# A change to a kernel

A Trainium2 kernel in raw Bass. Each change is traced through the code before it is run; then its result is given, and at the end why.

## The inputs

From the reference program:

~~~python
D_MODEL = 1024
BATCH = 1
SEQ = 512
DEPTH = 1
CHUNK = 64
N_MIXERS = 3
N_LAYERS_A = len(range(0, DEPTH, N_MIXERS))
N_LAYERS_B = len(range(1, DEPTH, N_MIXERS))
N_LAYERS_C = len(range(2, DEPTH, N_MIXERS))
RMS_EPS = 1e-6
D_FF = 4 * D_MODEL
CONV_W = 4
GDN_DK = 128
GDN_DV = 128
GDN_HEADS = D_MODEL // GDN_DK
GDN_QK = GDN_HEADS * GDN_DK
GDN_V = GDN_HEADS * GDN_DV
GDN_CONV_CH = 2 * GDN_QK + GDN_V
GDN_IN = GDN_CONV_CH + GDN_V + 2 * GDN_HEADS
S5_GROUP = 16
S5_GROUPS = D_MODEL // S5_GROUP
S5_STATE = 64
M2_INNER = 2 * D_MODEL
M2_HEAD_DIM = 64
M2_HEADS = M2_INNER // M2_HEAD_DIM
M2_GROUPS = 8
M2_HPG = M2_HEADS // M2_GROUPS
M2_STATE = 128
M2_BC = M2_GROUPS * M2_STATE
M2_CONV_CH = M2_INNER + 2 * M2_BC
M2_IN = M2_INNER + M2_CONV_CH + M2_HEADS
HEAD_DIM = 64
CONV_HEADS = 4
ATTN_HEADS = 8
SGU_HEADS = 4
CONV_W_2 = CONV_HEADS * HEAD_DIM
ATTN_W = ATTN_HEADS * HEAD_DIM
SGU_W = SGU_HEADS * HEAD_DIM
D_MIX = CONV_W_2 + ATTN_W + SGU_W
CONV_WIDTH = 3
def setup_inputs(seed=0):
    out = dict(first_inputs(seed))
    for name, value in second_inputs(seed + 1).items():
        if name != "x":
            out[name + "_2"] = value
    return out
def setup_inputs(seed=0):
    import zlib
    import numpy as np
    out = dict(_drawn_inputs(seed))
    spreads = {}
    factors = {'norm_mlp_g': 2.73,
     'gdn_o_norm_g': 3.709,
     'q_norm_g_2': 5.472,
     'k_norm_g_2': 7.43,
     'sgu_norm_g_2': 6.456,
     'sgu_b_2': 4.743,
     'norm3_g_2': 35.703}
    for name, (base, spread) in spreads.items():
        noise = np.random.default_rng([zlib.crc32(name.encode()), seed]).standard_normal(out[name].shape)
        drawn = base * np.exp(spread * noise) if base else spread * noise
        out[name] = __import__('jax').numpy.asarray(drawn.astype(out[name].dtype))
    for name, factor in factors.items():
        out[name] = (out[name] * factor).astype(out[name].dtype)
    return out
~~~

## The kernel

This version passes the check below. Parts that the changes do not touch are left out, as marked.

~~~python
from contextlib import ExitStack
import numpy as np
import concourse.bass as bass
from concourse import mybir
ACT = mybir.ActivationFunctionType
ALU = mybir.AluOpType
F32 = mybir.dt.float32
F32R = mybir.dt.float32r
BF16 = mybir.dt.bfloat16
P = 128
T = 512
D = 1024
KT = D // P
H = 8
# ... lines 15 to 24 left out
U_OUT1 = 4 * H
U_FF1 = U_OUT1 + KT
# ... lines 27 to 45 left out
class Unit:
    def __init__(self, const, reg=0, per=0):
        if isinstance(reg, int):
            const, reg, per = const + reg * per, 0, 0
        assert per % 4 == 0
        self.const, self.reg, self.per = const, reg, per
    def plus(self, n):
        return Unit(self.const + n, self.reg, self.per)
    def number(self, n=0):
        return self.const + n if self.per == 0 else self.reg * self.per + (self.const + n)
    def half(self, n=0):
        return self.const // 2 + n if self.per == 0 else self.reg * (self.per // 2) + (self.const // 2 + n)
    def known_below(self, n):
        return self.per == 0 and self.const < n
def build(nc, a, out):
    ctx = ExitStack()
    with ctx:
# ... lines 63 to 70 left out
        yh, yl = sb("yh", [P, KT, T], F32R), sb("yl", [P, KT, T], F32R)
# ... lines 72 to 93 left out
        kc, qc, vc, sk, sq = W(0), W(1), W(2), W(3), W(4)
# ... lines 95 to 100 left out
        tab5 = tabs.rearrange("p (x h) -> p x h", h=H)
# ... lines 102 to 104 left out
        cwall = par[:, PC["conv_w"][0]:PC["conv_w"][1]].rearrange("p (x h) -> p x h", h=H)
# ... lines 106 to 108 left out
        rows = nc.dram_tensor("rows", (2, C, H, P), F32, kind="Internal").ap()
# ... lines 110 to 116 left out
        rows_in, cur_done, conv_st = sem("rows_in"), sem("cur_done"), sem("conv_steps")
        silu_d, ksq_d, kss_mm, kln, krs, kqn = (sem("silu_done"), sem("kq_squared"), sem("kq_sums"), sem("kq_ln"),
# ... lines 119 to 128 left out
        osq_d, oss_d, oln, ors, o1_d, yb_d, yh_d, yl_d = (sem("o_squared"), sem("o_sums"), sem("o_ln"), sem("o_rstd"),
# ... lines 130 to 156 left out
        ph, pl = yh[:, 0:2, :], yl[:, 0:2, :]
# ... lines 158 to 177 left out
        def split_hi(act, u):
            act.wait_ge(w_in[u.const % 2], u.half(1) * 16)
            if not u.known_below(4):
                act.wait_ge(unit_done, u.number(-3))
            nc.scalar.activation(wh[u.const % 4][:], raw[u.const % 2][:], ACT.Copy).then_inc(hi_done, 1)
        def split_lo(dve, u):
            dve.wait_ge(hi_done, u.number(1))
            if not u.known_below(4):
                dve.wait_ge(unit_done, u.number(-3))
            nc.vector.tensor_tensor(wl[u.const % 4][:], raw[u.const % 2][:], wh[u.const % 4][:].bitcast(F32),
                                    ALU.subtract).then_inc(lo_done, 1)
        def unit_steps(pe, u, mh, ml, gate=None):
            b, s = u.const % 2, u.const % 4
            pe.wait_ge(lo_done, u.number(1))
            if not u.known_below(2):
                pe.wait_ge(evac[b], u.half())
            for k in range(KT):
                if gate is not None:
                    gate(k)
                hi, lo = ch(wh[s], k), ch(wl[s], k)
                nc.tensor.matmul(acc[b][:], hi, mh[:, k, :], start=(k == 0), stop=False)
                nc.tensor.matmul(acc[b][:], hi, ml[:, k, :], start=False, stop=False)
                mm = nc.tensor.matmul(acc[b][:], lo, mh[:, k, :], start=False, stop=(k == KT - 1))
                if k == KT - 1:
                    mm.then_inc(unit_done, 1)
                yield
        def run_unit(pe, u, mh, ml, gate=None):
            for _ in unit_steps(pe, u, mh, ml, gate):
                pass
        @block.sync
        def _(sp):
# ... lines 209 to 217 left out
            load_units(sp, 2, U_OUT1 + 2)
            sp.wait_ge(m_d, H * LEVELS)
            sp.dma_start(cst[:], a["cst2"]).then_inc(s_cst, 16)
            load_units(sp, U_OUT1 + 2, U_FF1)
            sp.wait_ge(o_d, H)
# ... lines 223 to 255 left out
        def pe_head_steps(pe, i):
            b = i - 1
            def first():
# ... lines 259 to 270 left out
                pe.wait_ge(silu_d, i * 4 - 1)
                for c in range(C):
                    last = nc.tensor.transpose(ch(ps[3], c), ch(vc, c), ident)
# ... lines 274 to 300 left out
                    last.then_inc(xt_d, 1)
                return step
            def w():
                pe.wait_ge(tt_d, i * LEVELS)
                for c in range(C):
                    last = nc.tensor.matmul(ch(ps[1], c), ch(kb, c), ch(TT, c), start=True, stop=True)
                last.then_inc(w_d, 1)
            def v(c):
                def step():
                    if c == 0:
                        pe.wait_ge(vb_d, i)
                    nc_ = nc.tensor
                    last = nc_.matmul(ch(ps[3], c), ch(TT, c), ch(vb, c), start=True, stop=(c == 0))
                    if c > 0:
                        if c == 1:
                            pe.wait_ge(nw_d, i)
                        pe.wait_ge(s_d, b * 3 + c)
                        last = nc_.matmul(ch(ps[3], c), ch(nw, c), S, start=False, stop=True)
                    last.then_inc(v_d, 1)
                    if c > 0:
                        if c == 1:
                            pe.wait_ge(qd_d, i)
                        nc_.matmul(ch(ps[5], c), S, ch(qd, c), start=True, stop=False)
                return step
            def os(c):
                def step():
                    pe.wait_ge(vn_d, b * 4 + c + 1)
                    if c < C - 1:
                        nc.tensor.matmul(ps[4][:, 0:P], ch(kd, c), ch(vn, c), start=True, stop=True).then_inc(su_d, 1)
                    if c == 0 and (not isinstance(i, int) or i > 1):
                        pe.wait_ge(o1_d, b)
                    last = nc.tensor.matmul(ch(ps[5], c), ch(vn, c), ch(qkd, c), start=(c == 0), stop=True)
                    if c == C - 1:
                        last.then_inc(o_d, 1)
                return step
            def norm():
                pe.wait_ge(osq_d, i)
                nc.tensor.matmul(ps[0][:], ones, osq, start=True, stop=True).then_inc(oss_d, 1)
            return ([first, level1] + [s for n in range(1, 7) for s in (x(n), tx(n))]
                    + [w] + [s for c in range(C) for s in (v(c), os(c))] + [norm])
        def pe_kq_norm(pe, i, n):
            if n == 0 and (not isinstance(i, int) or i > 0):
                pe.wait_ge(nw_d, i)
# ... lines 344 to 357 stand in the diff
                    if project:
                        for _ in range(FILL[at]):
# ... lines 360 to 365 stand in the diff
                    if n % KT == 0:
                        gates[n // KT]()
                    next(todo)
                    if n == 4 * KT - 2:
                        pe_kq_norm(pe, i, 0)
                        pe_kq_norm(pe, i, 1)
            if project:
                for _ in todo:
                    pass
        def pe_mlp(pe, base, g, x0, first):
            for n in range(KT):
                u = Unit(base + n, g, 16)
                if first and n == 0:
                    def gate(k):
                        pe.wait_ge(xl_done, x0 + k + 1)
                    run_unit(pe, u, xh, xl, gate)
                    rstd_mm(pe, x0 + KT)
                else:
                    run_unit(pe, u, xh, xl)
            for n in range(KT):
                u = Unit(base + KT + n, g, 16)
                gate = None
                if n == 0:
                    def gate(k):
                        pe.wait_ge(yl_done, hid_count(base, g) + k + 1)
                run_unit(pe, u, yh, yl, gate)
        def hid_count(base, g):
            return (0 if base == U_FF1 else FF_GROUPS * KT) + g * KT
        def rstd_mm(pe, sums):
            pe.wait_ge(accs_t, sums)
            nc.tensor.matmul(ps[0][:], ones, accb, start=True, stop=True).then_inc(rs_mm, 1)
        accb, rstd = W(27), W(28)
        yl_done = sem("hidden_split")
        hid_sq, hid_h = sem("hidden_squared"), sem("hidden_hi")
        def pe_pair_steps(pe, i):
            b = i - 1
            past = not isinstance(i, int) or i > 1
            def vtok():
                u = Unit(U_ATT - 4 + 2, i, 4)
                pe.wait_ge(evac[u.const % 2], u.half(1))
                pe.wait_ge(qk_ln, i * 2)
                for c in range(C):
                    last = nc.tensor.transpose(ch(ps[4], c), ch(vr, c), ident)
                last.then_inc(vt_mm, 1)
            def scores(n):
                rows_ = slice(HD * n, HD * (n + 1))
                def step():
# ... lines 413 to 416 left out
                    for kb, (z, at, _) in enumerate(ZAT):
                        nc.tensor.matmul(ps[z][:, at:at + T - kb * P], ch(kn, kb)[rows_, :], qn[rows_, kb * P:],
                                         start=(kb < 3), stop=False, skip_group_check=True)
                    for kb, (z, at, _) in enumerate(ZAT):
                        last = nc.tensor.matmul(ps[z][:, at:at + P], ident, negm, start=False, stop=False,
# ... lines 422 to 424 left out
            def suffix(n):
                def step():
                    pe.wait_ge(sp_d, b * 2 + n + 1)
                    for kb, (z, at, _) in enumerate(ZAT):
                        for k2 in range(kb, C):
                            at2, w2 = ZAT[k2][2], T - k2 * P
                            last = nc.tensor.matmul(ps[z][:, at + (k2 - kb) * P:at + T - kb * P],
# ... lines 432 to 435 left out
            def attend(n):
                def step():
# ... lines 438 to 442 left out
                    for kb, (_, _, at) in enumerate(ZAT):
                        last = nc.tensor.matmul(ps[3][HD * n:HD * (n + 1), kb * P:], ch(vt, kb)[:, HD * n:HD * (n + 1)],
                                                aw[:, at:at + T - kb * P], start=(kb == 0), stop=(kb == C - 1))
# ... lines 446 to 469 left out
        def pe_att(pe, i, head, project):
            normed = not (isinstance(i, int) and i == PAIRS)
            if not head:
# ... lines 473 to 481 left out
                run_unit(pe, Unit(U_ATT), xh, xl, gate)
                run_unit(pe, Unit(U_ATT + 1), xh, xl)
                run_unit(pe, Unit(U_ATT + 2), xh, xl)
                pe_qk_sum(pe, i, 0)
                pe_qk_sum(pe, i, 1)
                run_unit(pe, Unit(U_ATT + 3), xh, xl)
                return
            def units():
                for n in range(4):
                    yield from unit_steps(pe, Unit(U_ATT + n, i, 4), xh, xl)
            todo, done = units(), 0
            for at, step in enumerate(pe_pair_steps(pe, i)):
                step()
                for _ in range(ATT_FILL[at]):
                    next(todo)
# ... lines 497 to 499 left out
            for _ in todo:
                pass
        def pe_conv_sgu(pe):
            for t in range(2):
                pe.wait_ge(sg_sq, t + 1)
                nc.tensor.matmul(ps[5 - t][:], blk, (qs, ks)[t], start=True, stop=True).then_inc(sg_sum, 1)
            run_unit(pe, Unit(U_CONV + 4), xh, xl)
            for t in range(2):
                pe.wait_ge(sg_n, t + 1)
                for c in range(C):
                    last = nc.tensor.transpose(ch(ps[t], c), ch((qn, kn)[t], c), ident)
                last.then_inc(sg_tr, 1)
            last_unit = unit_steps(pe, Unit(U_CONV + 5), xh, xl)
            for _ in range(KT // 2):
                next(last_unit)
            pe.wait_ge(al_d, PAIRS)
            pe.wait_ge(sg_w, 1)
            for t in range(2):
                pe.wait_ge(sg_cp[t], 1)
                for n in range(2):
                    for c in range(C):
                        last = nc.tensor.matmul(ps[2 + t][HD * n:HD * (n + 1), c * P:(c + 1) * P],
                                                ch(vtok[t], c)[:, HD * n:HD * (n + 1)], ch(wsT, 2 * t + n),
                                                start=True, stop=True)
                last.then_inc(sg_mm, 1)
            for _ in last_unit:
                pass
        def mixed_gate(k):
            if k < 2:
                nc.tensor.wait_ge(y_lo, k + 1)
            elif k == 2:
                nc.tensor.wait_ge(al_d, PAIRS)
            elif k >= 6:
                nc.tensor.wait_ge(y_lo, k - 3)
        def pe_final(pe):
            for n in range(KT):
                def gate(k):
                    pe.wait_ge(xl_done, 4 * KT + k + 1)
                run_unit(pe, Unit(U_GATE + n), xh, xl, gate if n == 0 else None)
                if n == 0:
                    rstd_mm(pe, 5 * KT)
        @block.tensor
        def _(pe):
            pe.wait_ge(s_par, 32)
            rstd_mm(pe, KT)
            pe.wait_ge(xl_done, KT)
            pe_gdn(pe, 0, False, True)
# ... lines 547 to 558 stand in the diff
            pe_att(pe, 0, False, True)
            pe_att(pe, 1, True, True)
            with pe.Fori(2, PAIRS) as i:
                pe_att(pe, i, True, True)
            pe_att(pe, PAIRS, True, True)
            pe_conv_sgu(pe)
            for n in range(KT):
                run_unit(pe, Unit(U_OUT2 + n), yh, yl, mixed_gate if n == 0 else None)
            pe_mlp(pe, U_FF2, 0, 3 * KT, True)
            with pe.Fori(1, FF_GROUPS) as g:
                pe_mlp(pe, U_FF2, g, 0, False)
            pe_final(pe)
        def act_rstd(act, n, src, dst, scale, bias=0.0):
            act.wait_ge(rs_mm, n)
            nc.scalar.activation(dst, src, ACT.Ln, scale=scale, bias=EPS).then_inc(lnd, 1)
            act.wait_ge(lnd, n)
            nc.scalar.activation(dst, dst, ACT.Exp, scale=-0.5).then_inc(rst, 1)
        def act_silu(act, i, n, buf):
            nc.scalar.activation(buf, buf, ACT.Silu).then_inc(silu_d, 1)
        def act_gate_steps(act):
            def s1():
                act.wait_ge(g_dve, 4)
                nc.scalar.activation(small[:, 64:96], small[:, 0:32], ACT.Abs).then_inc(g_act, 1)
                act.wait_ge(g_act, 2)
                nc.scalar.activation(small[:, 64:96], small[:, 64:96], ACT.Exp, scale=-1.0).then_inc(g_act, 1)
                act.wait_ge(g_act, 3)
                nc.scalar.activation(small[:, 64:96], small[:, 64:96], ACT.Ln, bias=1.0).then_inc(g_act, 1)
                nc.scalar.activation(small[:, 128:160], small[:, 32:64], ACT.Exp, scale=-1.0).then_inc(g_act, 1)
                nc.scalar.activation(small[:, 160:168], par[:, PC["a_log"][0]:PC["a_log"][1]], ACT.Exp).then_inc(g_act, 1)
            def s2():
                act.wait_ge(g_dve, 8)
                nc.scalar.activation(tabs[:, 64:96], tabs[:, 0:32], ACT.Exp).then_inc(g_act, 1)
                nc.scalar.activation(tabs[:, 96:160], tabs[:, 96:160], ACT.Exp).then_inc(g_act, 1)
            def s3():
                act.wait_ge(g_dve, 10)
                act.dma_start(rows.rearrange("s c h t -> (s c h) t"), W(23)[0:64, 0:P]).then_inc(g_dma, 16)
            return s1, s2, s3
        def act_rows(act, i):
            for s, dst in ((0, grow), (1, brow)):
                src = rows[s][:, bass.ds(i, 1), :].rearrange("c a t -> (c a) t").partition_broadcast(P)
                act.dma_start(c3(dst), src).then_inc(rows_in, 16)
        def act_gdn(act, i, head, project):
            b = i - 1
            nonfirst = not isinstance(i, int) or i > 0
            def xcopy(n):
                act.wait_ge(x_d, b * 6 + n)
# ... lines 605 to 613 stand in the diff
                        act.wait_ge(conv_st, i * 12 + 4 * n)
                    else:
                        act.wait_ge(zp, 1)
                    nc.scalar.activation(xpad[:, 3:3 + T], acc[u.const % 2][:], ACT.Copy).then_inc(evac[u.const % 2], 1)
                else:
                    nc.scalar.activation(graw, acc[u.const % 2][:], ACT.Copy).then_inc(evac[u.const % 2], 1)
            if head:
                act.wait_ge(darg_d, i)
                nc.scalar.activation(dec, dec, ACT.Exp).then_inc(dec_d, 1)
                if not isinstance(i, int) or i > 1:
                    act.wait_ge(qd_d, b)
                act.wait_ge(rows_in, i * 32)
                nc.scalar.activation(eg, grow, ACT.Exp).then_inc(eg_d, 1)
                xcopy(1)
                if project:
                    take(0)
                xcopy(2)
                xcopy(3)
                if project:
                    take(1)
# ... lines 634 to 642 stand in the diff
            else:
                s1, s2, s3 = act_gate_steps(act)
                take(0)
                s1()
                take(1)
                s2()
                take(2)
                s3()
            if project:
                if head:
                    act_gs(act, i)
                act.wait_ge(conv_st, i * 12 + 4)
                nc.scalar.activation(kc, kc, ACT.Silu).then_inc(silu_d, 1)
                act.wait_ge(conv_st, i * 12 + 8)
# ... lines 657 to 668 stand in the diff
                    nc.scalar.activation(buf, ps[1 + n][:], ACT.Ln, bias=EPS).then_inc(kln, 1)
                    act.wait_ge(kln, i * 2 + n + 1)
                    nc.scalar.activation(buf, buf, ACT.Exp, scale=-0.5).then_inc(krs, 1)
                if not head:
                    act.wait_ge(g_dma, 16)
                    act_rows(act, i)
            else:
                act_gs(act, i)
                act_nw(act, i)
                act.preload_act_table_set(LN_EXP)
            if head:
                act.wait_ge(o_d, i)
                nc.scalar.activation(osq, ps[5][:], ACT.Square).then_inc(osq_d, 1)
                act.wait_ge(oss_d, i)
# ... lines 683 to 688 stand in the diff
        def act_gs(act, i):
            if not isinstance(i, int) or i > 1:
                act.wait_ge(yb_d, i - 1)
            act.wait_ge(evac[1], i * 2)
            nc.scalar.activation(gs, graw, ACT.Silu).then_inc(silu_d, 1)
        act_nrm = [KT]
        def act_norm_tile(act, m, b, half, gname):
            n = act_nrm[0]
            act_nrm[0] += 1
            act.wait_ge(evac[b], half)
            nc.scalar.activation(xh[:, m, :], h[:, m, :], ACT.Copy, scale=pc(gname, m)).then_inc(xh_done, 1)
            act.wait_ge(accs_t, n)
            nc.scalar.activation(W(26), h[:, m, :], ACT.Square).then_inc(sqs, 1)
            if gname == "fn_g":
                if m > 0:
                    act.wait_ge(sums2, m)
                nc.scalar.activation(sq2, h[:, m, :], ACT.Square, scale=pc("fin_g", m)).then_inc(sqs2, 1)
        def act_mlp(act, base, g, first, last, gname):
            for n in range(KT):
                u = Unit(base + n, g, 16)
                split_hi(act, u.plus(2))
                if first and n == 0:
                    act_rstd(act, 2 if base == U_FF1 else 3, ps[0][:], rstd, 1.0 / D)
                cnt = hid_count(base, g) + n
                act.wait_ge(evac[u.const % 2], u.half(1))
                if not isinstance(cnt, int) or cnt > 0:
                    act.wait_ge(yl_done, cnt)
                nc.scalar.activation(hs, hr, ACT.Square).then_inc(hid_sq, 1)
                act.wait_ge(hid_sq, cnt + 1)
                nc.scalar.activation(yh[:, n, :], hs, ACT.Copy).then_inc(hid_h, 1)
            for n in range(KT):
                u = Unit(base + KT + n, g, 16)
                if exists(u.plus(2)):
                    split_hi(act, u.plus(2))
                if last:
                    act_norm_tile(act, n, u.const % 2, u.half(1), gname)
        hr, hs = W(24), W(25)
        def act_rsqrt(act, buf, src, scale, summed, summed_n, ln_sem, rs_sem, n):
            act.wait_ge(summed, summed_n)
            nc.scalar.activation(buf, src, ACT.Ln, scale=scale, bias=EPS).then_inc(ln_sem, 1)
            act.wait_ge(ln_sem, n)
            nc.scalar.activation(buf, buf, ACT.Exp, scale=-0.5).then_inc(rs_sem, 1)
        def act_proj(act, n):
            u = U_PLE + n
            split_hi(act, Unit(u + 2))
# ... lines 734 to 744 left out
        def act_att(act, i, head, project):
# ... lines 746 to 748 left out
            def hi(n):
                split_hi(act, Unit(U_ATT + n + 2, i, 4))
            def soft(n):
# ... lines 752 to 754 left out
                for z, (at, w) in enumerate(ZBANK):
                    last = nc.scalar.activation(az[:, at:at + w], ps[z][:, 0:w], ACT.Abs)
# ... lines 757 to 761 left out
            def weights(n):
# ... lines 763 to 765 left out
                for z, (at, w) in enumerate(ZBANK):
                    last = nc.scalar.activation(aw[:, at:at + w], ps[z][:, 0:w], ACT.Exp)
                last.then_inc(aw_d, 1)
            def square(n):
                u = Unit(U_ATT + n, i, 4)
                act.wait_ge(evac[u.const % 2], u.half(1))
                if head:
# ... lines 773 to 776 left out
            if not head:
# ... lines 778 to 813 left out
        def act_conv_sgu(act):
# ... lines 815 to 821 left out
            split_hi(act, Unit(U_CONV + 6))
# ... lines 823 to 826 left out
            nc.scalar.activation(yh[:, 0, :], qr, ACT.Copy).then_inc(y_hi, 1)
            act.wait_ge(sg_tr, 1)
            nc.scalar.activation(vtok[0], ps[0][:], ACT.Copy).then_inc(sg_cp[0], 1)
            split_hi(act, Unit(U_CONV + 7))
            act.wait_ge(cv, 10)
            nc.scalar.activation(yh[:, 1, :], kr, ACT.Copy).then_inc(y_hi, 1)
            for t in range(2):
                act.wait_ge(sg_y, t + 1)
                nc.scalar.activation(yh[:, 6 + t, :], sgy[t], ACT.Copy).then_inc(y_hi, 1)
        def act_final(act):
            act_rstd(act, 4, ps[0][:], rstd, 1.0 / D)
            for n in range(KT):
                u = Unit(U_GATE + n)
                if exists(u.plus(2)):
                    split_hi(act, u.plus(2))
# ... lines 842 to 844 left out
        def _(act):
# ... lines 846 to 852 left out
            split_hi(act, Unit(0))
            act_rstd(act, 1, ps[0][:], W(20), 1.0 / D)
            for k in range(KT):
                if k == 4:
                    split_hi(act, Unit(1))
# ... lines 858 to 861 left out
            with act.Fori(2, H) as i:
                act_gdn(act, i, True, True)
            act_gdn(act, H, True, False)
            for n in range(KT):
                u = Unit(U_OUT1 + n)
                split_hi(act, u.plus(2))
# ... lines 868 to 878 left out
            for n in range(KT):
                u = Unit(U_OUT2 + n)
                split_hi(act, u.plus(2))
# ... lines 882 to 888 left out
        def _(pool):
# ... lines 890 to 903 left out
            with pool.Fori(2, H + 1) as i:
                masks(i)
        def dve_gate_steps(dve):
            ab = small[:, 0:64].rearrange("p (x c h) -> p c x h", x=2, c=C)
            def s1():
                dve.wait_ge(g_pe, 1)
                nc.vector.tensor_copy(W(22)[0:16, :], ps[1][0:16, :]).then_inc(g_dve, 1)
            def s2():
                dve.wait_ge(g_pe, 2)
                src = ps[2][:, 0:64].rearrange("p (c x h) -> p x c h", x=2, c=C)
                dtb = par[:, PC["dt_b"][0]:PC["dt_b"][1]].unsqueeze(1).broadcast_to([P, C, H])
                nc.vector.tensor_tensor(small[:, 0:32].rearrange("p (c h) -> p c h", c=C), src[:, 0], dtb,
                                        ALU.add).then_inc(g_dve, 1)
                nc.vector.tensor_copy(small[:, 32:64].rearrange("p (c h) -> p c h", c=C), src[:, 1]).then_inc(g_dve, 1)
                dve.wait_ge(g_act, 6)
                nc.vector.scalar_tensor_tensor(out=small[:, 64:96], in0=small[:, 0:32], scalar=0.0, in1=small[:, 64:96],
                                               op0=ALU.max, op1=ALU.add).then_inc(g_sp, 1)
                dve.wait_ge(g_sp, 1)
                ea = small[:, 160:168].unsqueeze(1).broadcast_to([P, C, H])
                nc.vector.scalar_tensor_tensor(out=small[:, 96:128].rearrange("p (c h) -> p c h", c=C),
                                               in0=small[:, 64:96].rearrange("p (c h) -> p c h", c=C), scalar=-1.0, in1=ea,
                                               op0=ALU.mult, op1=ALU.mult).then_inc(g_dve, 1)
                nc.vector.tensor_scalar(small[:, 128:160], small[:, 128:160], 1.0, None, ALU.add).then_inc(g_sp, 1)
                dve.wait_ge(g_sp, 2)
                nc.vector.reciprocal(tabs[:, 32:64], small[:, 128:160]).then_inc(g_dve, 1)
                dve.wait_ge(g_pe, 3)
                nc.vector.tensor_copy(tabs[:, 0:32], ps[3][:, 0:32]).then_inc(g_dve, 1)
                nc.vector.tensor_copy(tabs[:, 128:160], ps[3][:, 32:64]).then_inc(g_sp, 1)
                dve.wait_ge(g_sp, 3)
                dve.wait_ge(g_dve, 7)
                nc.vector.tensor_tensor(tabs[:, 96:128], tabs[:, 128:160], tabs[:, 0:32], ALU.subtract).then_inc(g_dve, 1)
            def s3():
                dve.wait_ge(g_act, 8)
                nc.vector.tensor_tensor(tabs[:, 64:96], tabs[:, 64:96], tabs[:, 32:64], ALU.mult).then_inc(g_dve, 1)
                dve.wait_ge(g_pe, 4)
                dve.wait_ge(g_dve, 9)
                nc.vector.tensor_copy(W(23)[0:64, 0:P], ps[4][0:64, 0:P]).then_inc(g_dve, 1)
            return s1, s2, s3
        g_sp = sem("gate_dve_inner")
        def tc(table, c):
            return tcur[:, table * C + c:table * C + c + 1]
        def dve_gdn(dve, i, head, project):
            b = i - 1
            def cur():
                if head:
# ... lines 949 to 955 stand in the diff
                if n == 0:
                    dve.wait_ge(cur_done, i * 2 + 1)
                sec = (1, 0, 2)[n]
# ... lines 959 to 968 stand in the diff
                    nc.vector.tensor_tensor(Ti, ps[1][:], Ti, ALU.add).then_inc(t_d, 1)
                    dve.wait_ge(xt_d, b * 6 + n)
                nc.vector.tensor_tensor(TT, ps[2][:], TT, ALU.add).then_inc(tt_d, 1)
            def take(n):
                split_lo(dve, Unit(n + 2, i, 4))
                if n < 3:
                    conv(n)
            cur()
            if head:
                dve.wait_ge(cur_done, i * 2)
                dve.wait_ge(rows_in, i * 32)
                for c in range(C):
                    ins = nc.vector.tensor_scalar(ch(dec, c), ch(grow, c), tc(0, c), 0.0, ALU.subtract, ALU.min)
                ins.then_inc(darg_d, 1)
                dve.wait_ge(dec_d, i)
                nc.vector.tensor_tensor(c3(dec), c3(dec), over_chunks(tri), ALU.mult).then_inc(dm_d, 1)
                dve.wait_ge(dm_d, i)
                dve.wait_ge(kk_d, i)
                nc.vector.tensor_tensor(Lt, ps[0][:], dec, ALU.mult).then_inc(lt1_d, 1)
                dve.wait_ge(lt1_d, i)
                nc.vector.tensor_tensor(Lt, Lt, brow, ALU.mult).then_inc(lt_d, 1)
                dve.wait_ge(qk_d, i)
                nc.vector.tensor_tensor(qkd, ps[1][:], dec, ALU.mult).then_inc(qkd_d, 1)
                dve.wait_ge(m_d, b * LEVELS + 1)
                nc.vector.tensor_tensor(c3(TT), c3(Mb[0]), over_chunks(ident), ALU.add).then_inc(tt_d, 1)
                dve.wait_ge(l1_d, i)
                nc.vector.tensor_tensor(c3(Ti), c3(ps[4][:]), over_chunks(ident), ALU.add).then_inc(t_d, 1)
                dve.wait_ge(ktr_d, i)
                for c in range(C):
                    nc.vector.tensor_scalar(ch(kb, c), ch(ps[2], c), tc(2, c), None, ALU.mult)
                    ins = nc.vector.tensor_scalar(ch(kd, c), ch(ps[2], c), tc(3, c), None, ALU.mult)
                ins.then_inc(ktok_d, 1)
                if project:
                    split_lo(dve, Unit(2, i, 4))
                upd(1)
                dve.wait_ge(vtr_d, i)
                for c in range(C):
                    ins = nc.vector.tensor_scalar(ch(vb, c), ch(ps[3], c), tc(1, c), None, ALU.mult)
                ins.then_inc(vb_d, 1)
                if project:
                    conv(0)
                upd(2)
                dve.wait_ge(eg_d, i)
                nc.vector.tensor_tensor(qd, qT, eg, ALU.mult).then_inc(qd_d, 1)
                if project:
                    split_lo(dve, Unit(3, i, 4))
                upd(3)
                if project:
                    conv(1)
                upd(4)
# ... lines 1019 to 1032 stand in the diff
                            nc.vector.tensor_copy(S, ps[4][:, 0:P]).then_inc(s_d, 1)
                        else:
# ... lines 1035 to 1040 stand in the diff
                take(0)
                s2()
                take(1)
                s3()
                take(2)
                split_lo(dve, Unit(5, i, 4))
            if project:
                for n, (dst, src, rs) in enumerate(((kT, kc, sk), (qT, qc, sq))):
                    dve.wait_ge(krs, i * 2 + n + 1)
# ... lines 1050 to 1055 stand in the diff
                dve.wait_ge(o1_d, i)
                dve.wait_ge(silu_d, i * 4)
                nc.vector.scalar_tensor_tensor(out=yb, in0=yb, scalar=pc("onorm_g"), in1=gs, op0=ALU.mult,
                                               op1=ALU.mult).then_inc(yb_d, 1)
                dve.wait_ge(yb_d, i)
                nc.vector.tensor_scalar(yh[:, bass.ds(b, 1), :], yb.unsqueeze(1), 1.0, None, ALU.mult).then_inc(yh_d, 1)
                dve.wait_ge(yh_d, i)
                nc.vector.tensor_tensor(yl[:, bass.ds(b, 1), :], yb.unsqueeze(1),
                                        yh[:, bass.ds(b, 1), :].bitcast(F32), ALU.subtract).then_inc(yl_d, 1)
        tile_n = [KT]
        def dve_stream_tile(dve, m, u, gname):
            b = u.const % 2
            dve.wait_ge(unit_done, u.number(1))
            nc.vector.tensor_tensor(h[:, m, :], acc[b][:], h[:, m, :], ALU.add).then_inc(evac[b], 1)
            if gname is None:
                return
            n = tile_n[0]
            tile_n[0] += 1
            dve.wait_ge(xh_done, n + 1)
            nc.vector.scalar_tensor_tensor(out=xl[:, m, :], in0=h[:, m, :], scalar=pc(gname, m),
                                           in1=xh[:, m, :].bitcast(F32), op0=ALU.mult, op1=ALU.subtract).then_inc(xl_done, 1)
            dve.wait_ge(sqs, n + 1)
            if m == 0:
                ins = nc.vector.tensor_copy(accb, W(26))
            else:
                dve.wait_ge(accs_t, n)
                ins = nc.vector.tensor_tensor(accb, accb, W(26), ALU.add)
            ins.then_inc(accs_t, 1)
            if gname == "fn_g":
                dve.wait_ge(sqs2, m + 1)
                if m == 0:
                    ins = nc.vector.tensor_copy(sum2, sq2)
                else:
                    dve.wait_ge(sums2, m)
                    ins = nc.vector.tensor_tensor(sum2, sum2, sq2, ALU.add)
                ins.then_inc(sums2, 1)
        def dve_mlp(dve, base, g, first, last, gname):
            for n in range(KT):
                u = Unit(base + n, g, 16)
                b = u.const % 2
                split_lo(dve, u.plus(2))
                cnt = hid_count(base, g) + n
                dve.wait_ge(unit_done, u.number(1))
                if first and n == 0:
# ... lines 1100 to 1105 left out
                nc.vector.tensor_tensor(yl[:, n, :], hs, yh[:, n, :].bitcast(F32), ALU.subtract).then_inc(yl_done, 1)
            for n in range(KT):
                u = Unit(base + KT + n, g, 16)
                if exists(u.plus(2)):
                    split_lo(dve, u.plus(2))
# ... lines 1111 to 1115 left out
        def dve_att(dve, i, head, project):
# ... lines 1117 to 1119 left out
            def lo(n):
                split_lo(dve, Unit(U_ATT + n + 2, i, 4))
            def softplus(n):
# ... lines 1123 to 1125 left out
                for z, (at, w) in enumerate(ZBANK):
                    last = nc.vector.scalar_tensor_tensor(out=spz[:, at:at + w], in0=ps[z][:, 0:w], scalar=0.0,
                                                          in1=az[:, at:at + w], op0=ALU.max, op1=ALU.add)
                last.then_inc(sp_d, 1)
            def normal(n):
                dve.wait_ge(qk_rs, i * 2 + n + 1)
                if head:
# ... lines 1133 to 1144 left out
            if not head:
                dve.wait_ge(p_hi, 1)
                nc.vector.tensor_tensor(pl, praw, ph.bitcast(F32), ALU.subtract).then_inc(p_lo, 1)
                split_lo(dve, Unit(U_PLE + 2))
                split_lo(dve, Unit(U_PLE + 3))
# ... lines 1150 to 1192 left out
            nc.vector.tensor_scalar(yh[:, bass.ds(b + 2, 1), :], ps[3][:].unsqueeze(1), 1.0, None, ALU.mult)\
              .then_inc(ah_d, 1)
            dve.wait_ge(ah_d, i)
            nc.vector.tensor_tensor(yl[:, bass.ds(b + 2, 1), :], ps[3][:].unsqueeze(1),
                                    yh[:, bass.ds(b + 2, 1), :].bitcast(F32), ALU.subtract).then_inc(al_d, 1)
# ... lines 1198 to 1212 left out
        def dve_conv_sgu(dve):
            def y_low(n, k, src):
                dve.wait_ge(y_hi, n + 1)
                nc.vector.tensor_tensor(yl[:, k, :], src, yh[:, k, :].bitcast(F32), ALU.subtract).then_inc(y_lo, 1)
# ... lines 1217 to 1224 left out
            split_lo(dve, Unit(U_CONV + 6))
# ... lines 1226 to 1233 left out
            split_lo(dve, Unit(U_CONV + 7))
# ... lines 1235 to 1241 left out
        def dve_final(dve):
# ... lines 1243 to 1249 left out
            for n in range(KT):
                u = Unit(U_GATE + n)
                if exists(u.plus(2)):
                    split_lo(dve, u.plus(2))
# ... lines 1254 to 1261 left out
        def _(dve):
# ... lines 1263 to 1272 left out
            split_lo(dve, Unit(0))
# ... lines 1274 to 1288 left out
            split_lo(dve, Unit(1))
            dve_gdn(dve, 0, False, True)
            dve_gdn(dve, 1, True, True)
            with dve.Fori(2, H) as i:
                dve_gdn(dve, i, True, True)
            dve_gdn(dve, H, True, False)
            for n in range(KT):
                u = Unit(U_OUT1 + n)
                split_lo(dve, u.plus(2))
# ... lines 1298 to 1308 left out
            for n in range(KT):
                u = Unit(U_OUT2 + n)
                split_lo(dve, u.plus(2))
# ... lines 1312 to 1328 left out
def pack(weights):
    def unit(w, col, row=0):
        return w[row:row + D, col:col + P].reshape(KT, P, P).transpose(1, 0, 2).reshape(P, D)
    w_in, w_out, w1, w2, w_in2, w_out2, w12, w22, proj, gate = weights
    units = [unit(w_in, sec * D + i * P) for i in range(H) for sec in (1, 0, 2, 3)]
    units += [unit(w_out, m * P) for m in range(KT)]
    mlp = [[unit(a, g * D + n * P) for n in range(KT)] + [unit(b, n * P, g * D) for n in range(KT)]
           for a, b in ((w1, w2), (w12, w22)) for g in range(FF_GROUPS)]
    units += sum(mlp[:FF_GROUPS], [])
    units += [proj[:, n * T:(n + 1) * T].reshape(2, P, T).transpose(1, 0, 2).reshape(P, D) for n in range(2)]
    heads = 2 * HD * PAIRS
    conv = 2 * P
    for j in range(PAIRS):
        units += [unit(w_in2, 3 * conv + sec * heads + j * P) for sec in range(4)]
    units += [unit(w_in2, sec * conv + t * P) for t in range(2) for sec in (1, 2, 0)]
    units += [unit(w_out2, m * P) for m in range(KT)]
    units += sum(mlp[FF_GROUPS:], [])
    units += [unit(gate, m * P) for m in range(KT)]
    assert len(units) == U_END
    return np.stack(units, axis=1)
# ... lines 1349 to 1352 left out
def launch(x, bacc, run):
# ... lines 1354 to 1356 left out
    cw = x["gdn_conv_w"][0].reshape(TAPS, 3, H, P).transpose(3, 1, 0, 2).reshape(P, -1)
    cw2 = x["conv_w_2"][0].reshape(TAPS2, 2, P).transpose(2, 1, 0).reshape(P, -1)
    params = np.concatenate([
# ... lines 1360 to 1362 left out
        np.broadcast_to(x["gdn_a_log"][0], (P, H)), np.broadcast_to(x["gdn_dt_bias"][0], (P, H)),
# ... lines 1364 to 1367 left out
    arrays = {
        "xT": x["x"][0].T, "pT": x["p_2"][0, 0].T, "params": params, "keep": keep, "levels": levels,
        "cst2": np.concatenate([second, sgu_w, sgu_b], axis=1),
        "w_ab": x["gdn_w_in"][0][:, 4 * D:].reshape(KT, P, 2 * H).transpose(1, 0, 2).reshape(P, -1),
# ... lines 1372 to 1381 left out
~~~

## The check

Each version is built for the chip and then run in the instruction-level simulator with its race detector on. The run must end, and the outputs must be finite and agree with the reference within bounds. A version can fail by a data race, a semaphore race, a deadlock, NaN or inf, wrong values, a read of memory that it has not written, or a refusal by the build. The simulator fills memory that was never written with NaN and refuses most reads of bytes that still belong to an earlier tile. The race detector takes semaphore waits and drains, with what follows from them, as order. Queue order serves between TensorE's matmuls and transposes, except in the row-tile case below; on another engine it does not order a compute instruction's write after an earlier compute instruction's read, whatever the distance. It also counts as data races, when nothing orders them, two engines on one PSUM bank and 32-partition quadrant, reads included; two matmuls from different row tiles of one tiling mode into one bank and quadrant; and two Pool instructions in which different Q7 cores both read or both write the same 16 partitions, the cores being counted from each operand's start partition. A wait on an engine's compute instruction covers its earlier compute instructions. Most reads of SBUF or PSUM bytes last written under another tensor's name are refused, padding included.

## Change 1, to the kernel above

~~~diff
--- before.py
+++ after.py
@@ -344,14 +344,27 @@
                 pe.wait_ge(tt_d, i * LEVELS)
             pe.wait_ge(ksq_d, i * 2 + n + 1)
             nc.tensor.matmul(ps[1 + n][:], ones, (sk, sq)[n], start=True, stop=True).then_inc(kss_mm, 1)
-        FILL = [3, 2, 1, 2, 2, 2, 2, 2, 2, 2, 2, 2, 2, 1, 1, 1, 1, 1, 0, 1, 0, 0, 0, 0]
+        FILL = [6, 2, 3, 0, 2, 0, 3, 0, 2, 0, 2, 0, 2, 2, 0, 1, 1, 0, 1, 0, 1, 0, 2, 2]
         KQ_AT = {18: 0, 20: 1}
         assert sum(FILL) == 4 * KT
-        def pe_gdn(pe, i, head, project):
+        LAST_FILL = [3, 2, 1, 0, 1, 0, 1, 0, 1, 0, 1, 0, 1, 1, 0, 0, 0, 0, 0, 0, 0, 0, 1, 1]
+        assert sum(LAST_FILL) == 2 * (KT - 1)
+        def pe_out_steps(pe):
+            firsts = [unit_steps(pe, Unit(U_OUT1 + n), yh, yl) for n in range(2)]
+            for unit in firsts:
+                for _ in range(KT - 1):
+                    next(unit)
+                    yield
+            pe.wait_ge(yl_d, H)
+            for unit in firsts:
+                for _ in unit:
+                    pass
+            yield
+        def pe_gdn(pe, i, head, project, out_steps=None):
             def units():
                 for n in range(4):
                     yield from unit_steps(pe, Unit(n, i, 4), xh, xl)
-            todo = units() if project else None
+            todo = units()
             if head:
                 for at, step in enumerate(pe_head_steps(pe, i)):
                     step()
@@ -360,6 +373,9 @@
                             next(todo)
                         if at in KQ_AT:
                             pe_kq_norm(pe, i, KQ_AT[at])
+                    else:
+                        for _ in range(LAST_FILL[at]):
+                            next(out_steps)
             else:
                 gates = pe_gate_steps(pe)
                 for n in range(4 * KT):
@@ -547,12 +563,11 @@
             pe_gdn(pe, 1, True, True)
             with pe.Fori(2, H) as i:
                 pe_gdn(pe, i, True, True)
-            pe_gdn(pe, H, True, False)
-            def y_gate(k):
-                if k == KT - 1:
-                    pe.wait_ge(yl_d, H)
-            for n in range(KT):
-                run_unit(pe, Unit(U_OUT1 + n), yh, yl, y_gate if n == 0 else None)
+            out_steps = pe_out_steps(pe)
+            pe_gdn(pe, H, True, False, out_steps)
+            next(out_steps)
+            for n in range(2, KT):
+                run_unit(pe, Unit(U_OUT1 + n), yh, yl)
             pe_mlp(pe, U_FF1, 0, KT, True)
             with pe.Fori(1, FF_GROUPS) as g:
                 pe_mlp(pe, U_FF1, g, 0, False)
@@ -605,9 +620,10 @@
                 if n > 1 or not isinstance(i, int) or i > 1:
                     act.wait_ge(xt_d, b * 6 + n - 1)
                 nc.scalar.activation(Xs, ps[0][:], ACT.Copy).then_inc(xs_d, 1)
-            def take(n):
+            def take(n, split=True):
                 u = Unit(n, i, 4)
-                split_hi(act, u.plus(2))
+                if split:
+                    split_hi(act, u.plus(2))
                 act.wait_ge(unit_done, u.number(1))
                 if n < 3:
                     if n > 0 or nonfirst:
@@ -634,9 +650,10 @@
                 xcopy(4)
                 xcopy(5)
                 if project:
-                    take(2)
+                    split_hi(act, Unit(4, i, 4))
                 xcopy(6)
                 if project:
+                    take(2, split=False)
                     act.wait_ge(lt_d, i)
                     act.wait_ge(eg_d, i)
                     act_rows(act, i)
@@ -657,12 +674,12 @@
                 nc.scalar.activation(qc, qc, ACT.Silu).then_inc(silu_d, 1)
                 if head:
                     act_nw(act, i)
-                act.wait_ge(conv_st, i * 12 + 12)
-                nc.scalar.activation(vc, vc, ACT.Silu).then_inc(silu_d, 1)
                 act.wait_ge(silu_d, i * 4 + 2)
                 nc.scalar.activation(sk, kc, ACT.Square).then_inc(ksq_d, 1)
                 nc.scalar.activation(sq, qc, ACT.Square).then_inc(ksq_d, 1)
-                take(3)
+                act.wait_ge(conv_st, i * 12 + 12)
+                nc.scalar.activation(vc, vc, ACT.Silu).then_inc(silu_d, 1)
+                split_hi(act, Unit(5, i, 4))
                 act.preload_act_table_set(LN_EXP)
                 for n, buf in enumerate((sk, sq)):
                     act.wait_ge(kss_mm, i * 2 + n + 1)
@@ -683,6 +700,8 @@
                 nc.scalar.activation(osq, ps[0][:], ACT.Ln, scale=1.0 / P, bias=EPS).then_inc(oln, 1)
                 act.wait_ge(oln, i)
                 nc.scalar.activation(osq, osq, ACT.Exp, scale=-0.5).then_inc(ors, 1)
+            if project:
+                take(3, split=False)
         def act_nw(act, i):
             act.wait_ge(w_d, i)
             nc.scalar.activation(nw, ps[1][:], ACT.Copy, scale=-1.0).then_inc(nw_d, 1)
@@ -949,7 +968,7 @@
                     nc.vector.tensor_copy(tcur.unsqueeze(2), tab5[:, :, bass.ds(b, 1)]).then_inc(cur_done, 1)
                 if project:
                     nc.vector.tensor_copy(cwc.unsqueeze(2), cwall[:, :, bass.ds(i, 1)]).then_inc(cur_done, 1)
-            def conv(n):
+            def conv_steps(n):
                 u = Unit(n, i, 4)
                 buf = (kc, qc, vc)[n]
                 dve.wait_ge(evac[u.const % 2], u.half(1))
@@ -959,10 +978,15 @@
                 def tap(j):
                     return cwc[:, sec * TAPS + j:sec * TAPS + j + 1]
                 nc.vector.tensor_scalar(buf, xpad[:, 3:3 + T], tap(3), None, ALU.mult).then_inc(conv_st, 1)
+                yield
                 for j in (2, 1, 0):
                     dve.wait_ge(conv_st, i * 12 + 4 * n + 3 - j)
                     nc.vector.scalar_tensor_tensor(out=buf, in0=xpad[:, j:j + T], scalar=tap(j), in1=buf,
                                                    op0=ALU.mult, op1=ALU.add).then_inc(conv_st, 1)
+                    yield
+            def conv(n):
+                for _ in conv_steps(n):
+                    pass
             def upd(n):
                 dve.wait_ge(xt_d, b * 6 + n) if n == 6 else dve.wait_ge(tx_d, b * 5 + n)
                 if n < 6:
@@ -1019,14 +1043,11 @@
                 if project:
                     split_lo(dve, Unit(4, i, 4))
                 upd(5)
-                if project:
-                    conv(2)
                 upd(6)
+                v_taps = conv_steps(2)
                 for c in range(C):
                     dve.wait_ge(v_d, b * 4 + c + 1)
                     nc.vector.tensor_copy(ch(vn, c), ch(ps[3], c)).then_inc(vn_d, 1)
-                    if project and c == 0:
-                        split_lo(dve, Unit(5, i, 4))
                     if c < C - 1:
                         dve.wait_ge(su_d, b * 3 + c + 1)
                         if c == 0:
@@ -1035,6 +1056,8 @@
                             dve.wait_ge(s_d, b * 3 + c)
                             nc.vector.scalar_tensor_tensor(out=S, in0=S, scalar=tc(4, c), in1=ps[4][:, 0:P],
                                                            op0=ALU.mult, op1=ALU.add).then_inc(s_d, 1)
+                    if project:
+                        next(v_taps)
             else:
                 s1, s2, s3 = dve_gate_steps(dve)
                 s1()
@@ -1050,6 +1073,8 @@
                     sc = (1.0, float(P) ** -0.5)[n]
                     nc.vector.scalar_tensor_tensor(out=dst, in0=src, scalar=sc, in1=rs, op0=ALU.mult, op1=ALU.mult)\
                       .then_inc(kqn, 1)
+                if head:
+                    split_lo(dve, Unit(5, i, 4))
             if head:
                 dve.wait_ge(ors, i)
                 nc.vector.tensor_tensor(yb, ps[5][:], osq, ALU.mult).then_inc(o1_d, 1)
~~~

### Trace

1. The hunks, in order.
 - PE: `FILL` is redistributed; `LAST_FILL` and `pe_out_steps` are added (units `U_OUT1`, `U_OUT1+1`; acc[0], acc[1]; yh, yl; `yl_d`). `pe_gdn` gains `out_steps`.
 - PE head H: the out steps run inside it. The tail, one `next(out_steps)`, replaces `y_gate`, and the remaining units start at 2.
 - ACT: `take` gets `split`. In a head, `split_hi` of unit 4 stays before xcopy(6) and the xpad copy moves after it.
 - ACT: the sk/sq squares move before the vc Silu. `split_hi(5)` stays, and the graw copy `take(3, split=False)` goes to the end.
 - DVE: `conv` becomes a generator. conv(2) is spread over the four vn steps, and `split_lo(5)` moves after the kqn pair.

2. Counts. The head steps are first, level1, six x/tx pairs, w, four v/os pairs and norm: 2+12+1+8+1 = 24, and both lists have 24 entries. The running sum of `FILL` is 6, 8, 11, 11, 13, 13, 16, 16, 18, 18, 20, 20, 22, 24, 24, 25, 26, 26, 27, 27, 28, 28, 30, 32. So unit 0 ends at step 1, unit 1 at step 6 (x3), unit 2 at step 13 (tx6), and unit 3 runs from step 15 to step 23. `LAST_FILL` gives 3, 5, 6, 6, 7, 7, 8, 8, 9, 9, 10, 10, 11, 12, then 13 and 14 at the end. That matches the 14 first yields; the fifteenth `next` runs both k=7 tails and meets the final `yield`, so no StopIteration arises.

3. Can PE unit starts block?
 - Head i, unit 0 at step 0: `lo_done` 4i+1 comes from `split_lo(4)` of head i-1, and evac[0] 2i from its take(2).
 - Unit 1 at step 2: `lo_done` 4i+2 comes from the moved `split_lo(5)`, and evac[1] 2i from the moved take(3), both in head i-1.
 - take(3) waits `unit_done` 4i (head i-1's unit 3). The last matmuls of that unit, after norm, have no further waits, so it closes.
 - Unit 2 at step 8: `split_hi(2)` and the evac are in take(0), after xcopy(1), and `split_lo(2)` is before upd(1).
 - Unit 3 at step 15: hi and evac[1] 2i+1 come from take(1) after xcopy(3), and lo from before upd(3). All are met.

4. ACT order in a middle head, i=3. xcopy(5), then `split_hi(Unit 16)` needs `unit_done` 13 (step 1). The DVE's `split_lo(4)` before upd(5) waits for that, and x5 needs only upd(4), so no cycle exists. xcopy(6), then take(2) waits `unit_done` 15 (step 13) and `conv_st` 44, which conv(1) after upd(3) gives. act_gs, the kc and qc Silus (`conv_st` 40, 44) and act_nw (`w_d`, step 14) follow, then the squares. None of these needs conv(2).

5. Does spreading conv(2) deadlock against the state chain? After vn(0) and the S copy, the first `next(v_taps)` waits evac[0] 2i+2, which is take(2). PE's v(1) needs `nw_d`, reached on ACT without conv(2). `pe_kq_norm` at steps 18 and 20 waits `ksq_d`, now incremented before `act.wait_ge(conv_st, i * 12 + 12)`. ACT then blocks until the fourth tap after vn(3), which needs v(3) at step 21. PE reaches that without further ACT work. Then come the vc Silu, `split_hi(5)`, Ln/Exp, `o_d`, osq, norm and ors. The DVE's kqn waits `krs` and its `split_lo(5)` waits the earlier `split_hi(5)`. Four trips of c with four yields complete all taps: conv_st goes 12i+8 to 12i+12. No cycle.

6. `silu_d` counts. gs gives 4i, kc 4i+1, qc 4i+2 and vc 4i+3. The wait for 4i+2 now stands exactly after qc, and PE's `i * 4 - 1` still means the previous head's vc. Consistent, also at i=0 with 1, 2, 3.

7. Same-engine hazards opened by the moves.
 - cwc is rewritten in `cur()` of the next head after the last tap read it. DVE has waited `krs`, whose ACT instruction follows ACT's wait for `conv_st` 12i+12. Ordered.
 - xpad: take(0) of the next head waits `conv_st` i*12. Ordered.
 - graw: act_gs reads it and take(3) later writes it, both on ACT. Between them `act.wait_ge(silu_d, i * 4 + 2)` covers the read. The next act_gs waits evac[1] 2(i+1).
 - vc: conv(2) writes it after PE's transposes of the old v, because DVE waited `vtr_d`.
 - kT and qT are rewritten by kqn. DVE's own qT read for qd is covered through `krs`, and PE's reads through `kss_mm`.
 - sk and sq: the squares follow ACT's wait on conv_st 12i+8, and those DVE instructions come after the previous kqn reads.

8. Head 0. ksq_d no longer implies `conv_st` 12, while PE's norm sums write ps[1] and ps[2], which the gate steps used. The DVE reads of ps[1] (s1) and ps[2] (s2) precede take(1) and its conv(1). The squares follow ACT's wait for conv_st 8, so both are ordered. PE's sums sit at n=30 and unit 3 ends at n=31, so ACT waits kss_mm, then `unit_done` 4 at the end. DVE's `split_lo(5)` in the gate branch waits hi_done 6. ACT gets there after conv_st 12, already issued by take(2). The new `if head:` avoids a second split.

9. PSUM in the v/os part. kss writes ps[1] after `nw_d` and ps[2] after w's wait for tt_d; the fills write acc only. v(c+1) follows os(c), which waited `vn_d`, so DVE's ps[3] read is over. A tap touches only SBUF. No bank conflict is added.

10. Head H=8, first out unit (32). At step 0 it waits lo_done 33 (head 7's `split_lo(4)`) and evac[0] 16. Unit 33 starts at step 6 and needs lo_done 34 and evac[1] 16, the latter from head 7's take(3). Both exist.
 Could PE read yh or yl slice 6 before head 7's DVE wrote it? k=6 of unit 32 comes at step 4, and no `yl_d` wait stands before it. Slices 0 to 5 come from heads 1 to 6, before DVE's head 7 work, which PE waited on. Slice 6 is written at the end of DVE head 7. The waits inside x and tx are left out, but x(2) works on the T that head 8's DVE builds after those writes, so a DVE wait must precede it. Waiting on a later DVE instruction covers the earlier ones. Slice 7 is read only after `pe.wait_ge(yl_d, H)`, and the write to it is disjoint from k<7.

11. Open groups. acc[0] and acc[1] each hold one group from k=0 to k=7, with other matmuls between into other banks. The Trainium skill's PSUM page says a start clears bits only in its own bank, so the partial sums survive. `unit_done` rises 33 then 34 in the tail. Slots wh/wl 0 and 1 stay held: unit 36's split waits unit_done 33, and units 34 and 35 use slots 2 and 3. Unit 34 waits evac[0] 17 from DVE, which waits unit_done 33. No cycle.

12. Semaphore counts on evac. ACT gives the first 16 of each and DVE the next ones only after unit_done 33 and 34, which follow PE's waits for 16. No foreign increment can meet an earlier wait.

13. Weighing. No fault was found in counts, order or banks. The riskiest new access is PE's read of yl slice 6 inside head H, ordered through the DVE results of head 8 that x(2) consumes; its wait line is not printed, which leaves a small doubt. The cwc rewrite closes through `krs`. The forecast is a pass.

Verdict before the run: it passes the check (chance of passing: 85 in 100).

### Result

The version passed the check.

## Why change 1 passed

A near version deadlocked:

~~~text
DeadlockException: Deadlock detected!
simulate(): machine quiescent with 32 timeline(s) still parked — deadlock:
  core 0 I-4544: parked on SemWait { wait: SyncWait { sync_type: semaphore, id: 109, ant_name: Some("unit_done"), wait_mode: sem_ge_imm, wait_value: Some(8), wait_reg: None }, receive_overhead_ns: 8 }
  core 0 I-587: parked on SemWait { wait: SyncWait { sync_type: semaphore, id: 162, ant_name: Some("o_squared"), wait_mode: sem_ge_imm, wait_value: Some(1), wait_reg: None }, receive_overhead_ns: 29 }
[cut]
~~~

From that version to this one:

~~~diff
--- before.py
+++ after.py
@@ -680,5 +680,5 @@
                 act.wait_ge(conv_st, i * 12 + 12)
                 nc.scalar.activation(vc, vc, ACT.Silu).then_inc(silu_d, 1)
-                take(3)
+                split_hi(act, Unit(5, i, 4))
                 act.preload_act_table_set(LN_EXP)
                 for n, buf in enumerate((sk, sq)):
@@ -701,4 +701,6 @@
                 act.wait_ge(oln, i)
                 nc.scalar.activation(osq, osq, ACT.Exp, scale=-0.5).then_inc(ors, 1)
+            if project:
+                take(3, split=False)
         def act_nw(act, i):
             act.wait_ge(w_d, i)
~~~

Moving evacuation of unit 3 could most easily have closed a loop. `FILL` has given 30 of the 32 chunks after the last `os`; the last two follow `norm`. Chunk 32 alone raises `unit_done` for unit 3. Before it, `norm` runs `pe.wait_ge(osq_d, i)`, and ACT raises `osq_d` only in its final `if head:` block.

The near version called `take(3)` before that block. For i=1 its `act.wait_ge(unit_done, u.number(1))` asks for 8. PE must pass `norm`, waiting for `o_squared` 1, to reach 8, while ACT stood before the Square that supplies it. The message prints both values: I-4544 on `unit_done` 8, I-587 on `o_squared` 1. Which engine owns each id is likely, inferred from the code.

The passing version leaves only `split_hi(act, Unit(5, i, 4))` there; for i=1 it needs `unit_done` 6, given at x3. The copy becomes `take(3, split=False)` after the `ors` work, so `osq_d` and the sums come first. Its `evac[1]` increment still serves the next head's unit 1 and `act_gs`. The rule is from the code: ACT waits in program order, so no wait may precede the increment on which its own supply depends.

On a chip. No chip run of this version is shown, and a pass in the simulator leaves that open.

The trace in hindsight. The forecast was right. Step 3 decided it: it placed the last matmuls of unit 3 "after norm" and found no further wait on them; step 5 listed `o_d`, osq and norm ahead of the end. Together they close the cycle of the near version, though step 13 ranked another place as riskiest. Step 10 rested on left-out lines: the wait in `x` that orders slice 6 of `yl` before chunk k=6 of unit 32, met at step 4 of head 8. The race detector's pass settles that doubt for the simulator; the line itself stays unseen.

To carry over. When matmul chunks are redistributed so that a unit ends after a step waiting on another engine, check that this engine raises that semaphore before it waits for the unit's completion.
